# A change to a kernel

A Trainium2 kernel in Tile for eight cores. Each change is traced through the code before it is run; then its result is given, and at the end why.

## The inputs

From the reference program:

~~~python
D_MODEL = 1024
BATCH = 1
SEQ = 512
DEPTH = 1
MIX_WIDTH = 512
RG_BLOCKS = 8
RG_BLOCK = MIX_WIDTH // RG_BLOCKS
RG_C = 8.0
CONV_WIDTH = 4
SB_HEADS = 8
SB_HEAD_DIM = MIX_WIDTH // SB_HEADS
Q_BLOCK = 128
HG_HEADS = 4
HG_KEY_DIM = MIX_WIDTH // HG_HEADS
HG_VAL_DIM = MIX_WIDTH // HG_HEADS
HG_CHUNK = 64
D_FF = 4 * D_MODEL
N_BRANCH = 3
N_NORMS = 4
EPS = 1e-6
LB_FLOOR = 1e-30
IN_WIDTHS = (MIX_WIDTH,) * 8 + (D_MODEL,) * 3
D_IN = 8 * MIX_WIDTH + 3 * D_MODEL
kernel_name = "hybrid_rglru_stickbreak_hgrn2_trunk"
_drawn_inputs = setup_float32
def setup_float32(seed: int = 0) -> dict:
    key = jax.random.key(0)
    ks = jax.random.split(key, 20)
    f32 = jnp.float32
    nrm = lambda k, s: jax.random.normal(k, s, f32)
    x = nrm(ks[0], (BATCH, SEQ, D_MODEL))
    ln_gains = 1.0 + 0.02 * nrm(ks[1], (DEPTH, N_NORMS, D_MODEL))
    w_in = nrm(ks[2], (DEPTH, D_MODEL, D_IN)) * D_MODEL ** -0.5
    conv_w = nrm(ks[3], (DEPTH, CONV_WIDTH, MIX_WIDTH)) * CONV_WIDTH ** -0.5
    conv_b = 0.01 * nrm(ks[4], (DEPTH, MIX_WIDTH))
    rg_w_a = nrm(ks[5], (DEPTH, RG_BLOCKS, RG_BLOCK, RG_BLOCK)) * RG_BLOCK ** -0.5
    rg_b_a = 0.01 * nrm(ks[6], (DEPTH, MIX_WIDTH))
    rg_w_x = nrm(ks[7], (DEPTH, RG_BLOCKS, RG_BLOCK, RG_BLOCK)) * RG_BLOCK ** -0.5
    rg_b_x = 0.01 * nrm(ks[8], (DEPTH, MIX_WIDTH))
    u = jax.random.uniform(ks[9], (DEPTH, MIX_WIDTH), f32, minval=0.9, maxval=0.999)
    p = u ** (1.0 / RG_C)
    rg_lambda = jnp.log(p) - jnp.log1p(-p)
    lb_logits = 0.1 * nrm(ks[10], (DEPTH, MIX_WIDTH))
    hgrn_norm = 1.0 + 0.02 * nrm(ks[11], (DEPTH, HG_VAL_DIM))
    w_branch = nrm(ks[12], (DEPTH, N_BRANCH, MIX_WIDTH, D_MODEL)) * MIX_WIDTH ** -0.5
    w_out = nrm(ks[13], (DEPTH, D_MODEL, D_MODEL)) * D_MODEL ** -0.5
    w_up = nrm(ks[14], (DEPTH, D_MODEL, D_FF)) * D_MODEL ** -0.5
    w_down = nrm(ks[15], (DEPTH, D_FF, D_MODEL)) * D_FF ** -0.5
    return {"x": x, "ln_gains": ln_gains, "w_in": w_in, "conv_w": conv_w, "conv_b": conv_b,
            "rg_w_a": rg_w_a, "rg_b_a": rg_b_a, "rg_w_x": rg_w_x, "rg_b_x": rg_b_x,
            "rg_lambda": rg_lambda, "lb_logits": lb_logits, "hgrn_norm": hgrn_norm,
            "w_branch": w_branch, "w_out": w_out, "w_up": w_up, "w_down": w_down}
def setup_float32(seed=0):
    import zlib
    import numpy as np
    out = dict(_drawn_inputs(seed))
    spreads = {}
    factors = {}
    for name, (base, spread) in spreads.items():
        noise = np.random.default_rng([zlib.crc32(name.encode()), seed]).standard_normal(out[name].shape)
        drawn = base * np.exp(spread * noise) if base else spread * noise
        out[name] = __import__('jax').numpy.asarray(drawn.astype(out[name].dtype))
    for name, factor in factors.items():
        out[name] = (out[name] * factor).astype(out[name].dtype)
    return out
def setup_inputs():
    return {k: jnp.asarray(v).astype(jnp.bfloat16) for k, v in setup_float32(0).items()}
~~~

## The kernel

This version passes the check below.

~~~python
import math
from concourse import mybir
import concourse.bass as bass
from concourse.masks import make_identity
from concourse.libnrt import PhysicalAddress, logical_to_physical_core_id
from concourse.kernels.custom_comms.operand import get_peer_info
bf = mybir.dt.bfloat16
f32 = mybir.dt.float32
AF = mybir.ActivationFunctionType
ALU = mybir.AluOpType
G8 = [list(range(8))]
ALLC = ("core_a", "core_b", "hbm")
def input_shard_spec():
    return {
        "w_up": (None, None, ALLC),
        "w_down": (None, ALLC, None),
        "conv_w": (None, None, ALLC),
        "conv_b": (None, ALLC),
        "rg_w_a": (None, ALLC, None, None),
        "rg_w_x": (None, ALLC, None, None),
        "rg_b_a": (None, ALLC),
        "rg_b_x": (None, ALLC),
        "rg_lambda": (None, ALLC),
        "hgrn_norm": (None, "hbm"),
    }
def kernel(tc, ins, outs):
    nc = tc.nc
    out = outs[0]
    ds = bass.ds
    V, S, P, T = nc.vector, nc.scalar, nc.gpsimd, nc.tensor
    x = ins["x"][0]
    w_in = ins["w_in"][0]
    with tc.sbuf_pool(name="sb", bufs=1) as sb, tc.psum_pool(name="ps", bufs=7) as pp, \
            tc.psum_pool(name="acc", bufs=1) as pa, \
            tc.manual_schedule(engines={mybir.EngineType.PE, mybir.EngineType.Activation, mybir.EngineType.Pool, mybir.EngineType.DVE}):
        def ps(shape, dt=f32):
            return pp.tile(shape, dt, name="bank")
        xb = [sb.tile([128, 1024], bf, name=f"xin{b}") for b in range(4)]
        lam = sb.tile([128, 1], bf, name="lam")
        g0r = sb.tile([8, 128], bf, name="g0r")
        with nc.allow_non_contiguous_dma(reason="small per-channel vectors"):
            for h in range(2):
                nc.gpsimd.dma_start(out=lam[h * 64:(h + 1) * 64, :],
                                    in_=ins["rg_lambda"][0].rearrange("(p o) -> p o", o=1))
        nc.gpsimd.dma_start(out=g0r[:], in_=ins["ln_gains"][0, 0].rearrange("(k p) -> k p", p=128))
        def xload(b):
            nc.sync.dma_start(out=xb[b][:], in_=x[b * 128:(b + 1) * 128, :])
        for b in range(4):
            xload(b)
        pid = nc.partition_id()
        win = sb.tile([128, 8, 1024], bf, name="win", tag="big16")
        head = pid // 2
        def wload(eng, c0, n, off):
            eng.dma_start(out=win[:, :, c0:c0 + n],
                          in_=w_in[:, ds(off, n)].rearrange("(k p) n -> p k n", p=128))
        cw = sb.tile([64, 4], bf, name="cw")
        cb = sb.tile([128, 1], bf, name="cb")
        bax = sb.tile([128, 2], bf, name="bax")
        hgn = sb.tile([128, 1], bf, name="hgn")
        wax = sb.tile([128, 128], bf, name="wax")
        wload(nc.sync, 0, 64, pid * 64 + 2560)
        wload(nc.sync, 64, 64, pid * 64 + 2048)
        cols = [(128, 1536), (192, None), (320, 512), (384, 1024), (448, 0), (512, 3584)]
        cols += [(576 + hc * 192 + c * 64, 4096 + c * 1024 + hc * 512) for hc in range(2) for c in range(3)]
        def col(src):
            return src.rearrange("(p o) -> p o", o=1)
        lo, hi = slice(0, 64), slice(64, 128)
        small_loads = [(cw[:], ins["conv_w"][0].rearrange("k p -> p k")), (hgn[hi, :], col(ins["hgrn_norm"][0])), (cb[lo, :], col(ins["conv_b"][0])),
                       (cb[hi, :], col(ins["conv_b"][0]))]
        for h in (lo, hi):
            small_loads += [(wax[h, 0:64], ins["rg_w_a"][0, 0]), (wax[h, 64:128], ins["rg_w_x"][0, 0])]
        for h in (lo, hi):
            small_loads += [(bax[h, 0:1], col(ins["rg_b_a"][0])), (bax[h, 1:2], col(ins["rg_b_x"][0]))]
        with nc.allow_non_contiguous_dma(reason="small per-channel vectors"):
            for (c0, off), (dst, src) in zip(cols, small_loads):
                if off is None:
                    wload(nc.sync, c0, 128, head * 128 + 3072)
                else:
                    wload(nc.sync, c0, 64, pid * 64 + off)
                nc.sync.dma_start(out=dst, in_=src)
        wb = sb.tile([128, 3, 4, 1024], bf, name="wb", tag="big24")
        wo = sb.tile([128, 8, 1024], bf, name="wo")
        xo = sb.tile([128, 512], bf, name="xo")
        gb = sb.tile([128, 2, 512], bf, name="gb")
        g3 = sb.tile([128, 256], bf, name="g3")
        def wbload(br):
            nc.sync.dma_start(out=wb[:, br], in_=ins["w_branch"][0, br].rearrange("(j p) n -> p j n", p=128))
        wbload(0)
        wbload(1)
        wbload(2)
        for h in range(2):
            nc.sync.dma_start(out=xo[h * 64:(h + 1) * 64, :], in_=x[ds(pid * 64, 64), h * 512:(h + 1) * 512])
            nc.sync.dma_start(out=gb[h * 64:(h + 1) * 64],
                              in_=ins["ln_gains"][0, 1:3, h * 512:(h + 1) * 512][None].to_broadcast([64, 2, 512]))
        for q in range(4):
            nc.sync.dma_start(out=g3[q * 32:(q + 1) * 32],
                              in_=ins["ln_gains"][0, 3:4, q * 256:(q + 1) * 256].to_broadcast([32, 256]))
        def woload(h):
            nc.sync.dma_start(out=wo[:, :, h * 512:(h + 1) * 512],
                              in_=ins["w_out"][0].rearrange("(k p) n -> p k n", p=128)[:, :, h * 512:(h + 1) * 512])
        woload(0)
        zerom = sb.tile([128, 512], bf, name="zerom")
        V.memset(zerom[:], 0.0)
        nhalf = sb.tile([128, 1], f32, name="nhalf")
        V.memset(nhalf[:], -0.5)
        euler = sb.tile([128, 1], f32, name="euler")
        V.memset(euler[:], math.exp(-1.0))
        ident = sb.tile([128, 128], bf, name="ident")
        make_identity(nc, ident[:])
        negm = sb.tile([128, 128], bf, name="negm")
        P.affine_select(out=negm[:], in_=zerom[:, 0:128], pattern=[[-1, 128]], compare_op=ALU.is_gt, fill=-1e30,
                        base=0, channel_multiplier=1)
        onesm = sb.tile([128, 128], bf, name="onesm")
        V.memset(onesm[:], 1.0)
        masks = sb.tile([128, 6, 32], bf, name="masks")
        V.memset(masks[0:32, 1:6, :], 0.0)
        A3 = sb.tile([128, 4, 128], bf, name="A3")
        V.memset(A3[:], 0.0)
        epst = sb.tile([128, 1], f32, name="epst")
        V.memset(epst[:], 1e-6)
        warm = ps([128, 512])
        for _ in range(10):
            T.matmul(warm[:], zerom[:, 0:128], zerom[:], start=True, stop=True)
        dsg = sb.tile([128, 1], f32, name="dsg")
        S.activation(out=dsg[:], in_=onesm[:, 0:1], func=AF.Ln)
        hT = sb.tile([128, 8, 512], bf, name="hT", tag="big8")
        fqps = ps([128, 512])
        vi = sb.tile([128, 4, 192], bf, name="vi")
        invs, tps = {}, {}
        g0f = sb.tile([128, 8], f32, name="g0f")
        g0p = ps([128, 8], bf)
        T.transpose(g0p[:], g0r[:], ident[0:8, 0:8])
        lamf = sb.tile([128, 1], f32, name="lamf")
        la = sb.tile([128, 1], f32, name="la")
        NA = 2
        def square(b):
            junk = sb.tile([128, 1024], bf, name="junk", bufs=2)
            ssq = sb.tile([128, 2], f32, name=f"ssq{b}")
            inv = sb.tile([128, 1], f32, name=f"inv{b}")
            if b < 2:
                S.activation(out=junk[:, 0:512], in_=xb[b][:, 0:512], func=AF.Square, accum_out=ssq[:, 0:1])
                V.scalar_tensor_tensor(out=junk[:, 512:1024], in0=xb[b][:, 512:1024], scalar=1.0,
                                       in1=xb[b][:, 512:1024], op0=ALU.mult, op1=ALU.mult, accum_out=ssq[:, 1:2])
                P.tensor_scalar(out=inv[:], in0=ssq[:, 0:1], scalar1=ssq[:, 1:2], scalar2=1024e-6, op0=ALU.add,
                                op1=ALU.add)
            else:
                S.activation(out=junk[:], in_=xb[b][:], func=AF.Square, accum_out=ssq[:, 0:1])
                P.tensor_scalar(out=inv[:], in0=ssq[:, 0:1], scalar1=1.0, scalar2=1024e-6, op0=ALU.mult, op1=ALU.add)
            P.tensor_tensor(out=inv[:], in0=inv[:], in1=nhalf[:], op=ALU.pow)
            invs[b] = inv
        def xscale(b):
            xs = sb.tile([128, 1024], bf, name="xs", bufs=2)
            V.tensor_scalar(out=xs[:], in0=xb[b][:], scalar1=invs[b][:], scalar2=None, op0=ALU.mult)
            tp = [ps([128, NA, 128], bf), ps([128, 8 - NA, 128], bf)]
            for k in range(8):
                T.transpose(tp[0][:, k, :] if k < NA else tp[1][:, k - NA, :], xs[:, k * 128:(k + 1) * 128], ident[:])
            tps[b] = tp
        def evac(b):
            t = slice(b * 128, (b + 1) * 128)
            for k in range(NA):
                S.activation(out=hT[:, k, t], in_=tps[b][0][:, k, :], func=AF.Copy, scale=g0f[:, k:k + 1])
            V.tensor_tensor(out=hT[:, NA:8, t], in0=tps[b][1][:],
                            in1=g0f[:, NA:8, None].to_broadcast([128, 8 - NA, 128]), op=ALU.mult)
        def fq(b):
            t = slice(b * 128, (b + 1) * 128)
            for k in range(8):
                T.matmul(fqps[:, t], win[:, k, 0:128], hT[:, k, t], start=(k == 0), stop=(k == 7))
        def vv(b):
            t = slice(b * 128, (b + 1) * 128)
            for k in range(8):
                T.matmul(vps[b // 2][:, b % 2, :], hT[:, k, t], win[:, k, 128:320], start=(k == 0), stop=(k == 7))
        def proj(c0):
            p_ = ps([128, 512])
            for k in range(8):
                T.matmul(p_[:], win[:, k, c0:c0 + 128], hT[:, k, :], start=(k == 0), stop=(k == 7))
            return p_
        square(0)
        square(1)
        square(2)
        xscale(0)
        V.tensor_scalar(out=g0f[:], in0=g0p[:], scalar1=32.0, scalar2=None, op0=ALU.mult)
        xscale(1)
        evac(0)
        S.activation(out=la[:], in_=lam[:], func=AF.Abs)
        P.tensor_tensor(out=la[:], in0=euler[:], in1=la[:], op=ALU.pow)
        square(3)
        fq(0)
        xscale(2)
        evac(1)
        S.activation(out=la[:], in_=la[:], func=AF.Ln, bias=1.0)
        S.activation(out=dsg[:], in_=zerom[:, 0:1], func=AF.Sigmoid)
        fq(1)
        xscale(3)
        evac(2)
        evac(3)
        V.tensor_copy(out=lamf[:], in_=lam[:])
        gsc = sb.tile([128, 1], f32, name="gsc")
        V.memset(gsc[0:64, :], 1.0)
        V.tensor_copy(out=gsc[64:128, :], in_=hgn[64:128, :])
        xr = sb.tile([128, 515], bf, name="xr")
        V.memset(xr[:, 0:3], 0.0)
        cwf = sb.tile([64, 4], f32, name="cwf")
        V.tensor_copy(out=cwf[:], in_=cw[:])
        dg = sb.tile([64, 4, 64], bf, name="dg")
        for k in range(4):
            V.tensor_scalar(out=dg[:, k, :], in0=ident[0:64, 0:64], scalar1=cwf[:, k:k + 1], scalar2=None,
                            op0=ALU.mult)
        pair = sb.tile([128, 128], f32, name="pair")
        quad = sb.tile([128, 128], f32, name="quad")
        for t_, w in ((pair, 64), (quad, 32)):
            for o in range(0, 128, w):
                V.tensor_copy(out=t_[o:o + w].rearrange("p (a b) -> p a b", b=w),
                              in_=ident[o:o + w, None, o:o + w].to_broadcast([w, 128 // w, w]))
        vps = [ps([128, 2, 192])]
        vv(0)
        fq(2)
        vv(1)
        fq(3)
        P.tensor_copy(out=masks[0:32, 0, :], in_=ident[0:32, 0:32])
        for i in range(5):
            m = 1 << i
            v = masks[0:32, 1 + i, :].rearrange("p (n two m) -> p n two m", two=2, m=m)[:, :, 1, :]
            o = onesm[0:32, 0:32].rearrange("p (n two m) -> p n two m", two=2, m=m)[:, :, 1, :]
            n = 32 // (2 * m)
            P.affine_select(out=v, in_=o, pattern=[[-2 * m, n], [0, m]], compare_op=ALU.is_ge, fill=0.0,
                            base=0, channel_multiplier=1)
            P.affine_select(out=v, in_=v, pattern=[[2 * m, n], [0, m]], compare_op=ALU.is_gt, fill=0.0,
                            base=m, channel_multiplier=-1)
        for q in range(1, 4):
            P.tensor_copy(out=masks[q * 32:(q + 1) * 32], in_=masks[0:32])
        sf = sb.tile([128, 512], f32, name="sf")[lo]
        S.activation(out=sf, in_=fqps[lo, :], func=AF.Sigmoid)
        kk = sb.tile([128, 512], bf, name="kk")[lo]
        S.activation(out=kk, in_=fqps[lo, :], func=AF.Sigmoid, scale=-1.0)
        sq = sb.tile([128, 512], bf, name="sq")
        S.activation(out=sq[hi, :], in_=fqps[hi, :], func=AF.Sigmoid)
        Es = {1: sb.tile([128, 512], f32, name="E1")[lo]}
        V.tensor_scalar(out=Es[1][:], in0=sf, scalar1=1e-30, scalar2=None, op0=ALU.add)
        for m in (1, 2, 4, 8, 16, 32, 64):
            Es[2 * m] = sb.tile([128, 256 // m], f32, name=f"E{2 * m}")[lo]
            Ev = Es[m][:].rearrange("p (n two) -> p n two", two=2)
            V.tensor_tensor(out=Es[2 * m][:], in0=Ev[:, :, 0], in1=Ev[:, :, 1], op=ALU.mult)
        qq = sb.tile([128, 512], bf, name="qq")[lo]
        V.tensor_tensor(out=qq, in0=fqps[hi, :], in1=sq[hi, :], op=ALU.mult)
        Qr = sb.tile([128, 512], f32, name="Qr")[lo]
        V.tensor_tensor(out=Qr, in0=qq, in1=Es[1][:], op=ALU.mult)
        Kr = sb.tile([128, 512], f32, name="Kr")[lo]
        P.tensor_copy(out=Kr, in_=kk)
        qkps = proj(320)
        rgps = proj(448)
        Lt = {}
        def level(m):
            L = sb.tile([128, 512], bf, name=f"L{m}")[lo]
            Lt[m] = L
            Lv = L[:].rearrange("p (n two m) -> p n two m", two=2, m=m)
            Qv = Qr[:].rearrange("p (n two m) -> p n two m", two=2, m=m)
            Kv = Kr[:].rearrange("p (n two m) -> p n two m", two=2, m=m)
            P.tensor_copy(out=Lv[:, :, 0, :], in_=Kv[:, :, 0, :])
            V.tensor_copy(out=Lv[:, :, 1, :], in_=Qv[:, :, 1, :])
            if m < 256:
                n = 512 // (2 * m)
                Ev = Es[m][:].rearrange("p (n two) -> p n two", two=2)
                V.tensor_tensor(out=Qv[:, :, 1, :], in0=Qv[:, :, 1, :],
                                in1=Ev[:, :, 0:1].to_broadcast([64, n, m]), op=ALU.mult)
                P.tensor_tensor(out=Kv[:, :, 0, :], in0=Kv[:, :, 0, :],
                                                    in1=Ev[:, :, 1:2].to_broadcast([64, n, m]), op=ALU.mult)
        ya = sb.tile([64, 1, 512], bf, name="ya")
        oo = sb.tile([128, 1, 512], bf, name="oo")
        ybo = sb.tile([128, 1, 512], bf, name="ybo")
        gt = sb.tile([128, 8, 192], bf, name="gt")
        gr = sb.tile([128, 8, 192], bf, name="gr")
        yar = sb.tile([64, 8, 1, 64], bf, name="yar")
        oor = sb.tile([128, 8, 1, 64], bf, name="oor")
        ybor = sb.tile([128, 8, 1, 64], bf, name="ybor")
        coll = tc.collective(replica_groups=G8, shared_outs=[gr[:], yar[:], oor[:], ybor[:]], sems=4, stream="a")
        cc = coll.__enter__()
        def a2a(i, dst, src, pat="R p c S f -> S p R c f"):
            inc = cc.remote_dma_broadcast_einops(dst[:], src, remote_sem=cc.sems[i], rearrange=pat)
            cc.wait_inc(cc.sems[i], inc, acquire=[dst[:]])
        gps = {}
        def gate(i):
            gp = ps([128, 2, 192])
            for si in range(2):
                t0 = (2 * i + si) * 64
                for k in range(8):
                    for hc in range(2):
                        T.matmul(gp[hc * 64:(hc + 1) * 64, si, :], hT[:, k, t0:t0 + 64],
                                 win[:, k, 576 + hc * 192:768 + hc * 192], start=(k == 0), stop=(k == 7))
            gps[i] = gp
        def gate_out(i, eng=P):
            tg = sb.tile([128, 2, 192], f32, name="tg", bufs=2)
            S.activation(out=tg[:], in_=gps[i][:], func=AF.Tanh, scale=0.5)
            eng.tensor_scalar(out=gt[:, 2 * i:2 * i + 2, :], in0=tg[:], scalar1=0.5, scalar2=0.5, op0=ALU.mult,
                              op1=ALU.add)
        qT = sb.tile([64, 512], bf, name="qT")
        kT = sb.tile([64, 512], bf, name="kT")
        S.activation(out=qT[:], in_=qkps[0:64, :], func=AF.Copy, scale=0.125)
        S.copy(out=kT[:], in_=qkps[64:128, :])
        chunks = [(512, [(3, 0)]), (512, [(2, 0), (0, 384)]), (256, [(1, 0)])]
        wts = {}
        prs = {tb: sb.tile([128, 128 * (tb + 1) + 1], bf, name=f"pr{tb}") for tb in range(4)}
        for tb in range(4):
            V.memset(prs[tb][:, 128 * (tb + 1):], 1.0)
        def attn_z(ci):
            w, parts = chunks[ci]
            zp = ps([128, w])
            for tb, off in parts:
                n = 128 * (tb + 1)
                T.matmul(zp[:, off:off + n], qT[:, tb * 128:(tb + 1) * 128], kT[:, 0:n], start=True, stop=True,
                         skip_group_check=True)
                T.matmul(zp[:, off + n - 128:off + n], ident[:], negm[:], start=False, stop=True,
                         skip_group_check=True)
            return zp
        def attn_sig(ci, zp):
            w, parts = chunks[ci]
            keep = sb.tile([128, w], f32, name=f"keep{ci}", tag=f"keep{ci}")
            S.activation(out=keep[:], in_=zp[:], func=AF.Sigmoid, scale=-1.0)
            sz = sb.tile([128, w], bf, name=f"sz{ci}")
            S.activation(out=sz[:], in_=zp[:], func=AF.Sigmoid)
            return keep, sz
        def attn_w(ci, keep, sz):
            for tb, off in chunks[ci][1]:
                n = 128 * (tb + 1)
                kv = keep[:, off:off + n][:, ::-1]
                V.tensor_tensor_scan(out=prs[tb][:, 0:n][:, ::-1], data0=kv, data1=kv, initial=1.0,
                                     op0=ALU.mult, op1=ALU.min)
                wt = sb.tile([128, n], bf, name=f"wt{tb}")
                V.tensor_tensor(out=wt[:], in0=sz[:, off:off + n], in1=prs[tb][:, 1:n + 1], op=ALU.mult)
                wts[tb] = wt
        z0 = attn_z(0)
        z1 = attn_z(1)
        z2 = attn_z(2)
        level(1)
        cbf = sb.tile([128, 1], f32, name="cbf")
        V.tensor_copy(out=cbf[:], in_=cb[:])
        lm = sb.tile([128, 1], f32, name="lm")
        V.tensor_scalar(out=lm[:], in0=lamf[:], scalar1=-1.0, scalar2=0.0, op0=ALU.mult, op1=ALU.max)
        cneg = sb.tile([128, 1], f32, name="cneg")
        V.tensor_scalar(out=cneg[:], in0=lm[:], scalar1=la[:], scalar2=-8.0, op0=ALU.add, op1=ALU.mult)
        S.activation(out=xr[:, 3:515], in_=rgps[:], func=AF.Copy, scale=gsc[:])
        sg = sb.tile([128, 512], bf, name="sg")
        S.activation(out=sg[64:128, :], in_=rgps[64:128, :], func=AF.Sigmoid)
        level(2)
        sz0 = attn_sig(0, z0)
        cps = ps([128, 256])
        for k in range(4):
            for h in range(2):
                T.matmul(cps[h * 64:(h + 1) * 64, :], dg[:, k, :], xr[0:64, h * 256 + k:h * 256 + k + 256],
                         start=(k == 0), stop=(k == 3))
        xc = sb.tile([128, 256], bf, name="xc")
        S.activation(out=xc[:], in_=cps[:], func=AF.Identity, bias=cbf[:])
        level(4)
        baxf = sb.tile([128, 2], f32, name="baxf")
        V.tensor_copy(out=baxf[:], in_=bax[:])
        level(8)
        gate(0)
        rps = ps([128, 2, 256])
        for h in range(2):
            hs = slice(h * 64, (h + 1) * 64)
            for i in range(2):
                T.matmul(rps[hs, i, :], wax[hs, i * 64:(i + 1) * 64], xc[hs, :], start=True, stop=True)
        vps.append(ps([128, 2, 192]))
        vv(2)
        vv(3)
        sz1 = attn_sig(1, z1)
        def small(sc, i, lt, rt):
            for tb in range(4):
                for q in range(4):
                    t = slice(tb * 128 + q * 32, tb * 128 + q * 32 + 32)
                    T.matmul(sc[q * 32:(q + 1) * 32, i, tb, :], lt[:, t], rt[:, t], start=True, stop=True,
                             tile_position=(0, q * 32), skip_group_check=True)
        Am = sb.tile([128, 6, 4, 32], bf, name="Am")
        def masked(sc, i0, n):
            V.tensor_tensor(out=Am[:, i0:i0 + n], in0=sc[:],
                            in1=masks[:, i0:i0 + n, None, :].to_broadcast([128, n, 4, 32]), op=ALU.mult)
        sca = ps([128, 4, 4, 32])
        small(sca, 0, kk, qq)
        for i in range(3):
            small(sca, 1 + i, Lt[1 << i], Lt[1 << i])
        level(16)
        scb = ps([128, 2, 4, 32])
        small(scb, 0, Lt[8], Lt[8])
        small(scb, 1, Lt[16], Lt[16])
        attn_w(0, *sz0)
        level(32)
        masked(sca, 0, 4)
        ri = sb.tile([128, 2, 256], f32, name="ri", tag="sf")
        for i in range(2):
            S.activation(out=ri[:, i, :], in_=rps[:, i, :], func=AF.Sigmoid, bias=baxf[:, i:i + 1])
        gate_out(0)
        sz2 = attn_sig(2, z2)
        level(64)
        level(128)
        level(256)
        th = sb.tile([128, 256], f32, name="th")
        S.activation(out=th[:], in_=ri[:, 0, :], func=AF.Tanh, scale=cneg[:])
        a = sb.tile([128, 256], f32, name="a")
        S.activation(out=a[:], in_=ri[:, 0, :], func=AF.Exp, scale=cneg[:])
        ix = sb.tile([128, 256], f32, name="ix")
        a2 = sb.tile([128, 256], f32, name="a2")
        S.activation(out=a2[:], in_=a[:], func=AF.Square)
        P.tensor_tensor(out=ix[:], in0=ri[:, 1, :], in1=xc[:], op=ALU.mult)
        for i in range(2):
            S.copy(out=vi[:, 2 * i:2 * i + 2, :], in_=vps[i][:])
        gate(1)
        gate(2)
        V.scalar_tensor_tensor(out=a2[:], in0=a2[:], scalar=1.0, in1=th[:], op0=ALU.add, op1=ALU.mult)
        V.tensor_scalar(out=a2[:], in0=a2[:], scalar1=-1.0, scalar2=0.0, op0=ALU.mult, op1=ALU.max)
        masked(scb, 4, 2)
        A2 = sb.tile([128, 2, 4, 32], bf, name="A2")
        P.tensor_tensor(out=A2[:], in0=Am[:, 0:2], in1=Am[:, 2:4], op=ALU.add)
        P.tensor_tensor(out=A2[:], in0=A2[:], in1=Am[:, 4:6], op=ALU.add)
        for q in range(4):
            qs = slice(q * 32, q * 32 + 32)
            P.tensor_tensor(out=A3[qs, :, qs], in0=A2[qs, 0], in1=A2[qs, 1], op=ALU.add)
        attn_w(1, *sz1)
        attn_w(2, *sz2)
        sc67 = ps([128, 4, 96])
        for tb in range(4):
            t0 = tb * 128
            T.matmul(sc67[0:64, tb, 32:96], Lt[64][:, t0:t0 + 64], Lt[64][:, t0 + 64:t0 + 128], start=True, stop=True,
                     skip_group_check=True)
            for j in range(2):
                T.matmul(sc67[j * 64:j * 64 + 32, tb, 0:32], Lt[32][:, t0 + j * 64:t0 + j * 64 + 32],
                         Lt[32][:, t0 + j * 64 + 32:t0 + j * 64 + 64], start=True, stop=True,
                         tile_position=(0, j * 64), skip_group_check=True)
        sc8 = ps([128, 2, 128])
        for j in range(2):
            T.matmul(sc8[:, j, :], Lt[128][:, 2 * j * 128:(2 * j + 1) * 128],
                     Lt[128][:, (2 * j + 1) * 128:(2 * j + 2) * 128], start=True, stop=True)
        sc9 = ps([128, 2, 256])
        for j in range(2):
            T.matmul(sc9[:, j, :], Lt[256][:, j * 128:(j + 1) * 128], Lt[256][:, 256:512], start=True, stop=True)
        gate_out(1)
        mu = sb.tile([128, 256], f32, name="mu")
        sqn = sb.tile([128, 256], f32, name="sqn")
        S.activation(out=sqn[:], in_=a2[:], func=AF.Sqrt)
        S.activation(out=dsg[:], in_=zerom[:, 0:1], func=AF.Tanh)
        S.copy(out=A3[0:64, :, 64:128], in_=sc67[0:64, :, 32:96])
        for j in range(2):
            S.copy(out=A3[j * 64:j * 64 + 32, :, j * 64 + 32:j * 64 + 64], in_=sc67[j * 64:j * 64 + 32, :, 0:32])
        A6 = sb.tile([128, 256], bf, name="A6")
        S.copy(out=A6[:], in_=sc8[:].rearrange("p b t -> p (b t)"))
        A7 = sb.tile([128, 512], bf, name="A7")
        S.copy(out=A7[:], in_=sc9[:].rearrange("p b t -> p (b t)"))
        P.tensor_tensor(out=mu[:], in0=sqn[:], in1=ix[:], op=ALU.mult)
        P.tensor_tensor(out=ybo[hi, 0, :], in0=xr[64:128, 3:515], in1=sg[64:128, :], op=ALU.mult)
        gate_out(2)
        wT = sb.tile([128, 10, 128], bf, name="wT")
        order = [(3, s) for s in range(4)] + [(2, s) for s in range(3)] + [(0, 0)] + [(1, s) for s in range(2)]
        where = {p: i for i, p in enumerate(order)}
        def attn_t(lo, hi, eng):
            wtp = ps([128, hi - lo, 128], bf)
            for i in range(lo, hi):
                tb, s_ = order[i]
                T.transpose(wtp[:, i - lo, :], wts[tb][:, s_ * 128:(s_ + 1) * 128], ident[:])
            eng(out=wT[:, lo:hi, :], in_=wtp[:])
        attn_t(0, 4, S.copy)
        gate(3)
        gate_out(3)
        attn_t(4, 10, V.tensor_copy)
        ops = pa.tile([128, 512], f32, name="ops")
        def av(A, col, sblk, tblk, start=False):
            T.matmul(ops[:, tblk * 128:(tblk + 1) * 128], vi[:, sblk, 64:192], A[:, col:col + 128],
                     start=start, stop=True, skip_group_check=True)
        for b in range(4):
            av(A3[:, b, :], 0, b, b, start=(b == 0))
        av(A6, 0, 0, 1)
        av(A6, 128, 2, 3)
        for j in range(2):
            for tb in range(2):
                av(A7, j * 256 + tb * 128, j, 2 + tb)
        V.tensor_copy(out=mu[0:64, 0:1], in_=ix[0:64, 0:1])
        hs0 = sb.tile([128, 256], f32, name="hs0")
        V.tensor_tensor_scan(out=hs0[0:64, :], data0=a[0:64, :], data1=mu[0:64, :], initial=0.0, op0=ALU.mult,
                             op1=ALU.add)
        car = sb.tile([128, 1], f32, name="car")
        V.tensor_copy(out=car[64:128, :], in_=hs0[0:64, 255:256])
        S.copy(out=oo[:, 0, :], in_=ops[:])
        a2a(3, oor, oo[:].rearrange("p c (s f) -> p c s f", s=8))
        for i, cp in ((1, S.copy), (0, V.tensor_copy)):
            ybp = ps([128, 256])
            for tb in (2 * i + 1, 2 * i):
                for s_ in range(tb + 1):
                    T.matmul(ybp[:, (tb % 2) * 128:(tb % 2) * 128 + 128], vi[:, s_, 0:128], wT[:, where[(tb, s_)], :],
                             start=(s_ == 0), stop=(s_ == tb))
            cp(out=ybo[lo, 0, i * 256:(i + 1) * 256], in_=ybp[lo, :])
        S.copy(out=ya[:, 0, 0:256], in_=hs0[0:64, :])
        V.tensor_tensor_scan(out=ya[:, 0, 256:512], data0=a[64:128, :], data1=mu[64:128, :], initial=car[64:128, :],
                             op0=ALU.mult, op1=ALU.add)
        a2a(1, ybor, ybo[:].rearrange("p c (s f) -> p c s f", s=8))
        a2a(2, yar, ya[:].rearrange("p c (s f) -> p c s f", s=8))
        a2a(0, gr, gt[:], "R p S f -> S p R f")
        coll.__exit__(None, None, None)
        wu = sb.tile([128, 8, 512], bf, name="wu")
        wd = sb.tile([128, 4, 1024], bf, name="wd")
        S.activation(out=dsg[:], in_=epst[:], func=AF.Sqrt)
        S.copy(out=wo[0:64, 0, 512:513], in_=ya[:, 0, 511:512])
        S.copy(out=wu[0:64, 0, 0:1], in_=ya[:, 0, 511:512])
        woload(1)
        nc.sync.dma_start(out=wu[:], in_=ins["w_up"][0].rearrange("(k p) n -> p k n", p=128))
        warm = ps([128, 512])
        for _ in range(9):
            T.matmul(warm[:], zerom[:, 0:128], zerom[:], start=True, stop=True)
        st = sb.tile([128, 3], f32, name="st")
        def jk(w=512):
            t_ = sb.tile([128, 512], bf, name="jk", tag="junk", bufs=2)
            return t_[:, 0:w]
        yKb = sb.tile([128, 4, 64], bf, name="yKb")
        yKg = sb.tile([128, 4, 64], bf, name="yKg")
        yKa = sb.tile([128, 4, 64], bf, name="yKa")
        def regroup(k_, r_, engs):
            rv = r_.rearrange("p (j two) c f -> p two (j c) f", two=2)
            engs[0](out=k_[lo], in_=rv[:, 0])
            engs[1](out=k_[hi], in_=rv[:, 1])
        osum = sb.tile([128, 4, 64], f32, name="osum")
        orv = oor[:].rearrange("p (j two) c f -> p two (j c) f", two=2)
        V.tensor_tensor(out=osum[:], in0=orv[:, 0], in1=orv[:, 1], op=ALU.add)
        regroup(yKb, ybor[lo], (V.tensor_copy, V.tensor_copy))
        osq = sb.tile([128, 4, 64], bf, name="osq")
        V.tensor_tensor(out=osq[:], in0=osum[:], in1=osum[:], op=ALU.mult)
        rin = sb.tile([128, 2], f32, name="rin")
        regroup(yKa, yar[:], (S.copy, S.copy))
        regroup(yKg, ybor[hi], (V.tensor_copy, V.tensor_copy))
        def prod(tag, a_, b_):
            t_ = sb.tile([128, 512], f32, name=f"pr_{tag}", tag=tag)
            P.tensor_tensor(out=t_[:], in0=a_, in1=b_, op=ALU.mult)
            return t_
        g12 = prod("Qr", gb[:, 0], gb[:, 1])
        xg2 = prod("Kr", xo[:], gb[:, 1])
        def gview(c):
            return gr[:, :, c * 64:(c + 1) * 64]
        def branch(br, src, mid=None):
            bp = ps([128, 8, 64])
            for j in range(4):
                if mid and j == 1:
                    mid()
                for h in range(2):
                    T.matmul(bp[h * 64:(h + 1) * 64].rearrange("p r f -> p (r f)"), src[:, j, :],
                             wb[:, br, j, h * 512:(h + 1) * 512], start=(j == 0), stop=(j == 3))
            return bp
        nps = ps([128, 2])
        def head_sums():
            for j in range(2):
                for h in range(2):
                    T.matmul(nps[h * 64:(h + 1) * 64, j:j + 1], osq[:, 2 * j + h, :], onesm[:, 0:1],
                             start=True, stop=True)
        bpb = branch(1, yKb, head_sums)
        S.activation(out=rin[:], in_=nps[:], func=AF.Sqrt, scale=1.0 / 128, bias=epst[:])
        V.reciprocal(out=rin[:], in_=rin[:])
        rhi = sb.tile([128, 2], bf, name="rhi")
        rlo = sb.tile([128, 2], bf, name="rlo")
        V.tensor_copy(out=rhi[:], in_=rin[:])
        V.tensor_tensor(out=rlo[:], in0=rin[:], in1=rhi[:], op=ALU.subtract)
        og = sb.tile([128, 4, 64], f32, name="og")
        V.tensor_tensor(out=og[:], in0=osum[:], in1=yKg[:], op=ALU.mult)
        rbp = ps([128, 4, 64])
        def rb():
            for j in range(2):
                for n, r_ in enumerate((rhi, rlo)):
                    for h in range(2):
                        T.matmul(rbp[h * 64:(h + 1) * 64, 2 * j:2 * j + 2, :].rearrange("p a f -> p (a f)"),
                                 r_[:, j:j + 1].to_broadcast([128, 64]), ident[:], start=(n == 0), stop=(n == 1))
        bpa = branch(0, yKa, rb)
        mT = sb.tile([128, 4, 128], bf, name="mT")
        mtps = [ps([128, 2, 128]) for _ in range(2)]
        gb_ = [sb.tile([128, 8, 64], bf, name=f"gbr{c}", tag=f"L{1 << c}") for c in range(3)]
        def mul(c, i, src):
            rs = slice(i * 4, i * 4 + 4)
            V.tensor_tensor(out=gb_[c][:, rs], in0=src, in1=gview(c)[:, rs], op=ALU.mult)
        def tr(c, i):
            for k in range(2):
                for h in range(2):
                    T.matmul(mtps[i][h * 64:(h + 1) * 64, k, :], gb_[c][:, i * 4 + 2 * k + h, :], ident[:],
                             start=(c == 1 and k == 0), stop=True, skip_group_check=True)
        mul(1, 0, bpb[:, 0:4])
        tr(1, 0)
        yc = sb.tile([128, 4, 64], bf, name="yc")
        V.tensor_tensor(out=yc[:], in0=og[:], in1=rbp[:], op=ALU.mult)
        mul(1, 1, bpb[:, 4:8])
        for i in range(2):
            mul(0, i, bpa[:, i * 4:i * 4 + 4])
        bpc = [ps([128, 4, 64]) for _ in range(2)]
        for i in range(2):
            for j in range(4):
                for h in range(2):
                    T.matmul(bpc[i][h * 64:(h + 1) * 64].rearrange("p r f -> p (r f)"), yc[:, j, :],
                             wb[:, 2, j, h * 512 + i * 256:h * 512 + i * 256 + 256], start=(j == 0), stop=(j == 3))
            mul(2, i, bpc[i][:])
            if i == 0:
                tr(1, 1)
        tr(0, 0)
        tr(2, 0)
        tr(0, 1)
        tr(2, 1)
        S.copy(out=mT[:, 0:2, :], in_=mtps[0][:])
        V.tensor_copy(out=mT[:, 2:4, :], in_=mtps[1][:])
        splits = [slice(0, 192), slice(192, 384), slice(384, 512)]
        o12 = sb.tile([128, 512], f32, name="o12", tag="E1")
        o_ps = []
        for cs in splits:
            o_ps.append(ps([128, cs.stop - cs.start]))
        for ch in range(2):
          for cs, op_ in zip(splits, o_ps):
            for cc_ in (2 * ch, 2 * ch + 1):
                for hc in range(2):
                    for h in range(2):
                        T.matmul(op_[h * 64:(h + 1) * 64, :], mT[:, cc_, hc * 64:(hc + 1) * 64],
                                 wo[:, hc * 4 + cc_, h * 512 + cs.start:h * 512 + cs.stop],
                                 start=(cc_ == 0 and hc == 0), stop=(cc_ == 3 and hc == 1))
        for i, cs in enumerate(splits):
            S.activation(out=jk(cs.stop - cs.start), in_=o_ps[i][:], func=AF.Square, accum_out=st[:, i:i + 1])
            V.tensor_tensor(out=o12[:, cs], in0=o_ps[i][:], in1=g12[:, cs], op=ALU.mult)
        warm = ps([128, 512])
        def keep_warm(n, b_=None):
            for _ in range(n):
                T.matmul((b_ or warm)[:], zerom[:, 0:128], zerom[:], start=True, stop=True)
        stp = ps([128, 1])
        for i in range(3):
            T.matmul(stp[:], pair[:], st[:, i:i + 1], start=(i == 0), stop=(i == 2))
        keep_warm(4)
        r1 = sb.tile([128, 1], f32, name="r1")
        S.activation(out=r1[:], in_=stp[:], func=AF.Sqrt, scale=1.0 / 1024, bias=epst[:])
        V.reciprocal(out=r1[:], in_=r1[:])
        xh = sb.tile([128, 512], bf, name="xh")
        kcs = [(0, 1), (1, 2), (2, 4)]
        h2T = [sb.tile([128, 2, c1 - c0, 64], bf, name=f"h2T{c0}") for c0, c1 in kcs]
        ha = [sb.tile([128, 8, 2 * (c1 - c0), 64], bf, name=f"ha{c0}") for c0, c1 in kcs]
        with tc.collective(replica_groups=G8, shared_outs=[t_[:] for t_ in ha], sems=3, stream="b") as cc:
            for i, (c0, c1) in enumerate(kcs):
                cs = slice(c0 * 128, c1 * 128)
                V.scalar_tensor_tensor(out=xh[:, cs], in0=o12[:, cs], scalar=r1[:], in1=xg2[:, cs], op0=ALU.mult,
                                       op1=ALU.add)
                tp = ps([128, c1 - c0, 2, 64], bf)
                for c in range(c0, c1):
                    T.transpose(tp[:, c - c0].rearrange("p h f -> p (h f)"), xh[:, c * 128:(c + 1) * 128], ident[:])
                S.copy(out=h2T[i][:].rearrange("p h c f -> p c h f"), in_=tp[:])
                inc = cc.remote_dma_broadcast_einops(ha[i][:], h2T[i][:].rearrange("p h c f -> p (h c) f"),
                                                     remote_sem=cc.sems[i], repeat="R p k f -> S p R k f")
                cc.wait_inc(cc.sems[i], inc, acquire=[ha[i][:]])
        keep_warm(4)
        og1 = sb.tile([128, 512], f32, name="og1", tag="keep0")
        x1 = sb.tile([128, 512], f32, name="x1", tag="keep1")
        for i, cs in enumerate(splits):
            V.tensor_tensor(out=og1[:, cs], in0=o_ps[i][:], in1=gb[:, 0, cs], op=ALU.mult)
        V.scalar_tensor_tensor(out=x1[:], in0=og1[:], scalar=r1[:], in1=xo[:], op0=ALU.mult, op1=ALU.add)
        n2 = sb.tile([128, 1], f32, name="n2")
        S.activation(out=jk(), in_=x1[:], func=AF.Square, accum_out=n2[:])
        S.copy(out=wd[:, 0, 0:1], in_=x1[:, 0:1])
        nc.sync.dma_start(out=wd[:], in_=ins["w_down"][0].rearrange("(k p) n -> p k n", p=128))
        u = sb.tile([128, 4, 512], bf, name="u")
        ups = [ps([128, 512]) for _ in range(4)]
        def up(i):
            c0, c1 = kcs[i]
            for c in range(4):
                for j in range(2 * (c1 - c0)):
                    k = (j // (c1 - c0)) * 4 + c0 + j % (c1 - c0)
                    T.matmul(ups[c][:].rearrange("p (r f) -> p r f", r=8), wu[:, k, c * 128:(c + 1) * 128],
                             ha[i][:, :, j, :], start=(i == 0 and j == 0), stop=(c1 == 4 and j == 2 * (c1 - c0) - 1))
        up(0)
        up(1)
        n2p = ps([128, 1])
        T.matmul(n2p[:], pair[:], n2[:], start=True, stop=True)
        r2s = sb.tile([128, 1], f32, name="r2s")
        V.tensor_scalar(out=r2s[:], in0=n2p[:], scalar1=1.0 / 1024, scalar2=1e-6, op0=ALU.mult, op1=ALU.add)
        V.reciprocal(out=r2s[:], in_=r2s[:])
        up(2)
        for c in range(4):
            rl = sb.tile([128, 512], bf, name="rl", bufs=2)
            S.activation(out=rl[:], in_=ups[c][:], func=AF.Relu)
            V.tensor_tensor(out=u[:, c, :], in0=rl[:], in1=rl[:], op=ALU.mult)
        x1q = [sb.tile([128, 256], f32, name=f"x1q{i}") for i in range(2)]
        r2q = [sb.tile([128, 1], f32, name=f"r2q{i}") for i in range(2)]
        for hf in range(2):
            for q in range(4):
                P.tensor_copy(out=r2q[hf][q * 32:(q + 1) * 32, :],
                              in_=r2s[(q // 2) * 64 + hf * 32:(q // 2) * 64 + hf * 32 + 32, :])
                P.tensor_copy(out=x1q[hf][q * 32:(q + 1) * 32, :],
                              in_=x1[(q // 2) * 64 + hf * 32:(q // 2) * 64 + hf * 32 + 32,
                                     (q % 2) * 256:(q % 2) * 256 + 256])
        dd_ = sb.tile([128, 2, 8, 256], bf, name="dd", tag="big8")
        dd = [dd_[:, 0]]
        dd1 = [dd_[:, 1].rearrange("p r f -> p (r f)")[:, i * 1024:(i + 1) * 1024].rearrange("p (r f) -> p r f", r=8)
               for i in range(2)]
        dr_ = sb.tile([128, 2, 8, 256], bf, name="dr", tag="big16")
        dr = [dr_[:, 0]]
        dr1 = [dr_[:, 1].rearrange("p r f -> p (r f)")[:, i * 1024:(i + 1) * 1024].rearrange("p (r f) -> p r f", r=8)
               for i in range(2)]
        yo = [sb.tile([128, 256], bf, name=f"yo{i}") for i in range(2)]
        yall_ = sb.tile([128, 2, 8, 256], bf, name="yall", tag="big24")
        yall = [yall_[:, i] for i in range(2)]
        V.memset(yall_[:], 0.0)
        with tc.collective(replica_groups=G8, shared_outs=[dr_[:], yall_[:]], sems=5, stream="c") as cc:
            def send(i, rows, dst, src):
                inc = cc.remote_dma_broadcast_einops(dst[rows], src[rows], remote_sem=cc.sems[i],
                                                     rearrange="R p S f -> S p R f")
                cc.wait_inc(cc.sems[i], inc, acquire=[dst[rows]])
            for grp in ((0, 1), (2,), (3,)):
                dps = {s2: ps([128, 2, 256]) for s2 in grp}
                for c in range(4):
                    for s2 in grp:
                        for si in range(2):
                            t0 = (s2 * 2 + si) * 64
                            for q in range(4):
                                T.matmul(dps[s2][q * 32:(q + 1) * 32, si, :], u[:, c, t0:t0 + 32],
                                         wd[:, c, q * 256:(q + 1) * 256], start=(c == 0 and si == 0),
                                         stop=(c == 3), tile_position=(0, q * 32), skip_group_check=True)
                for s2 in grp:
                    (V.tensor_copy if s2 % 2 else S.copy)(out=dd[0][:, 2 * s2:2 * s2 + 2, :], in_=dps[s2][:])
            send(0, slice(0, 128), dr[0], dd[0])
            halves = (slice(0, 64), slice(64, 128))
            wdv = [wd[:, c, :].rearrange("p (a q n f) -> p n q a f", a=2, q=2, n=2) for c in range(4)]
            for pp_ in range(2):
                for g in range(4):
                    dp = [ps([128, 2, 128]) for _ in range(2)]
                    for c in range(4):
                        for hi in range(2):
                            t0 = (2 * g + hi) * 64 + 32
                            for q in range(2):
                                T.matmul(dp[hi][hi * 64 + q * 32:hi * 64 + (q + 1) * 32], u[:, c, t0:t0 + 32],
                                         wdv[c][:, pp_, q], start=(c == 0),
                                         stop=(c == 3), tile_position=(0, hi * 64 + q * 32))
                    for hi, cp in enumerate((S.copy, V.tensor_copy)):
                        for a in range(2):
                            cp(out=dd1[pp_][halves[a], 2 * g + hi, :], in_=dp[hi][halves[hi], a, :])
                send(1 + pp_, slice(0, 128), dr1[pp_], dd1[pp_])
            s3 = [sb.tile([128, 1 + hf], f32, name=f"s3{hf}") for hf in range(2)]
            yt = [sb.tile([128, 256], f32, name=f"yt{hf}") for hf in range(2)]
            def reduce(src, w):
                mp = ps([128, w])
                for r in range(8):
                    T.matmul(mp[:], ident[:], src[:, r, :], start=(r == 0), stop=(r == 7))
                return mp
            def squares(hf, pc, mp):
                w = mp.shape[1]
                cs = slice(pc * w, (pc + 1) * w)
                S.activation(out=jk(w), in_=mp[:], func=AF.Square, scale=r2q[hf][:], accum_out=s3[hf][:, pc:pc + 1])
                V.scalar_tensor_tensor(out=yt[hf][:, cs], in0=mp[:], scalar=r2q[hf][:], in1=g3[:, cs],
                                       op0=ALU.mult, op1=ALU.mult)
            def gather(hf):
                for arm in tc.SwitchCoreId([mybir.EngineType.Pool], n=256):
                    rank = arm.logical % 8
                    node = arm.node_id_4
                    root = PhysicalAddress.from_phys(logical_to_physical_core_id(arm.logical - rank, node), node_id=node)
                    peer = get_peer_info(arm.pa, root)
                    cc.remote_dma(yall[hf][:, rank, :], yo[hf][:], remote_sem=cc.sems[3 + hf], pid=root.pnc,
                                  routing_id=root.rid, dma_engine_mask=peer.peer_dma_mask)
                    if rank == 0:
                        inc = 0
                        for r in range(8):
                            src = PhysicalAddress.from_phys(logical_to_physical_core_id(arm.logical + r, node),
                                                            node_id=node)
                            inc += get_peer_info(src, root).peer_dma_mask.bit_count()
                        cc.wait_inc(cc.sems[3 + hf], inc, acquire=[yall[hf]])
            def norm(hf):
                p3 = ps([128, 1])
                for pc in range(1 + hf):
                    T.matmul(p3[:], quad[:], s3[hf][:, pc:pc + 1], start=(pc == 0), stop=(pc == hf))
                r3 = sb.tile([128, 1], f32, name=f"r3{hf}")
                S.activation(out=r3[:], in_=p3[:], func=AF.Sqrt, scale=1.0 / 1024, bias=epst[:])
                V.reciprocal(out=r3[:], in_=r3[:])
                V.scalar_tensor_tensor(out=yo[hf][:], in0=yt[hf][:], scalar=r3[:], in1=x1q[hf][:], op0=ALU.mult,
                                       op1=ALU.add)
                gather(hf)
            mp0 = reduce(dr[0], 256)
            squares(0, 0, mp0)
            mp1 = reduce(dr1[0], 128)
            norm(0)
            squares(1, 0, mp1)
            mp2 = reduce(dr1[1], 128)
            squares(1, 1, mp2)
            norm(1)
        for hf in range(2):
            for q in range(4):
                (nc.sync if q % 2 else nc.scalar).dma_start(
                    out=out[0].rearrange("(r h f) (q c) -> h q f r c", r=8, h=2, q=4)[hf, q],
                    in_=yall[hf][q * 32:(q + 1) * 32])
~~~

## The check

Each version is built for the chip and then run in the instruction-level simulator with its race detector on. The run must end, and the outputs must be finite and agree with the reference within bounds. A version can fail by a data race, a semaphore race, a deadlock, NaN or inf, wrong values, a read of memory that it has not written, or a refusal by the build. The simulator fills memory that was never written with NaN and refuses most reads of bytes that still belong to an earlier tile. Tile gives a tile its slot at its first write; tiles of one tag take their slots in the order in which the code first writes them, while other ready work may be reordered; a deadlock over slots is found when the kernel is built.

## Change 1, to the kernel above

~~~diff
--- before.py
+++ after.py
@@ -92,9 +92,8 @@
             nc.sync.dma_start(out=xo[h * 64:(h + 1) * 64, :], in_=x[ds(pid * 64, 64), h * 512:(h + 1) * 512])
             nc.sync.dma_start(out=gb[h * 64:(h + 1) * 64],
                               in_=ins["ln_gains"][0, 1:3, h * 512:(h + 1) * 512][None].to_broadcast([64, 2, 512]))
-        for q in range(4):
-            nc.sync.dma_start(out=g3[q * 32:(q + 1) * 32],
-                              in_=ins["ln_gains"][0, 3:4, q * 256:(q + 1) * 256].to_broadcast([32, 256]))
+        nc.sync.dma_start(out=g3[:].rearrange("(f q) c -> f q c", q=4),
+                          in_=ins["ln_gains"][0, 3].rearrange("(q c) -> q c", q=4)[None].to_broadcast([32, 4, 256]))
         def woload(h):
             nc.sync.dma_start(out=wo[:, :, h * 512:(h + 1) * 512],
                               in_=ins["w_out"][0].rearrange("(k p) n -> p k n", p=128)[:, :, h * 512:(h + 1) * 512])
@@ -207,10 +206,18 @@
                             op0=ALU.mult)
         pair = sb.tile([128, 128], f32, name="pair")
         quad = sb.tile([128, 128], f32, name="quad")
-        for t_, w in ((pair, 64), (quad, 32)):
+        perm = sb.tile([128, 128], bf, name="perm")
+        q4 = sb.tile([128, 32], f32, name="q4")
+        for t_, w in ((pair, 64),):
             for o in range(0, 128, w):
                 V.tensor_copy(out=t_[o:o + w].rearrange("p (a b) -> p a b", b=w),
                               in_=ident[o:o + w, None, o:o + w].to_broadcast([w, 128 // w, w]))
+        tokr = sb.tile([128, 2, 128], f32, name="tokr")
+        V.tensor_copy(out=tokr[:].rearrange("p h (f q) -> p (h f) q", q=4),
+                      in_=pair[:, 0:64, None].to_broadcast([128, 64, 4]))
+        V.tensor_reduce(out=q4[:], in_=ident[:].rearrange("p (f q) -> p f q", q=4), axis=mybir.AxisListType.X, op=ALU.add)
+        V.tensor_copy(out=quad[:].rearrange("p (f q) -> p f q", q=4), in_=q4[:, :, None].to_broadcast([128, 32, 4]))
+        V.tensor_copy(out=perm[:].rearrange("p (f q) -> p f q", q=4), in_=ident[:].rearrange("p (q f) -> p f q", q=4))
         vps = [ps([128, 2, 192])]
         vv(0)
         fq(2)
@@ -659,25 +666,24 @@
                              ha[i][:, :, j, :], start=(i == 0 and j == 0), stop=(c1 == 4 and j == 2 * (c1 - c0) - 1))
         up(0)
         up(1)
-        n2p = ps([128, 1])
-        T.matmul(n2p[:], pair[:], n2[:], start=True, stop=True)
-        r2s = sb.tile([128, 1], f32, name="r2s")
+        n2p = ps([128, 2])
+        for hf in range(2):
+            T.matmul(n2p[:, hf:hf + 1], tokr[:, hf, :], n2[:],
+                     start=True, stop=True)
+        r2s = sb.tile([128, 2], f32, name="r2s")
         V.tensor_scalar(out=r2s[:], in0=n2p[:], scalar1=1.0 / 1024, scalar2=1e-6, op0=ALU.mult, op1=ALU.add)
         V.reciprocal(out=r2s[:], in_=r2s[:])
+        r2q = [r2s[:, hf:hf + 1] for hf in range(2)]
         up(2)
         for c in range(4):
             rl = sb.tile([128, 512], bf, name="rl", bufs=2)
             S.activation(out=rl[:], in_=ups[c][:], func=AF.Relu)
             V.tensor_tensor(out=u[:, c, :], in0=rl[:], in1=rl[:], op=ALU.mult)
         x1q = [sb.tile([128, 256], f32, name=f"x1q{i}") for i in range(2)]
-        r2q = [sb.tile([128, 1], f32, name=f"r2q{i}") for i in range(2)]
         for hf in range(2):
-            for q in range(4):
-                P.tensor_copy(out=r2q[hf][q * 32:(q + 1) * 32, :],
-                              in_=r2s[(q // 2) * 64 + hf * 32:(q // 2) * 64 + hf * 32 + 32, :])
-                P.tensor_copy(out=x1q[hf][q * 32:(q + 1) * 32, :],
-                              in_=x1[(q // 2) * 64 + hf * 32:(q // 2) * 64 + hf * 32 + 32,
-                                     (q % 2) * 256:(q % 2) * 256 + 256])
+            for a in range(2):
+                nc.sync.dma_start(out=x1q[hf][:].rearrange("(f a b) c -> a f b c", a=2, b=2)[a],
+                                  in_=x1[a * 64 + hf * 32:a * 64 + hf * 32 + 32, :].rearrange("f (b c) -> f b c", b=2))
         dd_ = sb.tile([128, 2, 8, 256], bf, name="dd", tag="big8")
         dd = [dd_[:, 0]]
         dd1 = [dd_[:, 1].rearrange("p r f -> p (r f)")[:, i * 1024:(i + 1) * 1024].rearrange("p (r f) -> p r f", r=8)
@@ -729,13 +735,13 @@
             def reduce(src, w):
                 mp = ps([128, w])
                 for r in range(8):
-                    T.matmul(mp[:], ident[:], src[:, r, :], start=(r == 0), stop=(r == 7))
+                    T.matmul(mp[:], perm[:], src[:, r, :], start=(r == 0), stop=(r == 7))
                 return mp
             def squares(hf, pc, mp):
                 w = mp.shape[1]
                 cs = slice(pc * w, (pc + 1) * w)
-                S.activation(out=jk(w), in_=mp[:], func=AF.Square, scale=r2q[hf][:], accum_out=s3[hf][:, pc:pc + 1])
-                V.scalar_tensor_tensor(out=yt[hf][:, cs], in0=mp[:], scalar=r2q[hf][:], in1=g3[:, cs],
+                S.activation(out=jk(w), in_=mp[:], func=AF.Square, scale=r2q[hf], accum_out=s3[hf][:, pc:pc + 1])
+                V.scalar_tensor_tensor(out=yt[hf][:, cs], in0=mp[:], scalar=r2q[hf], in1=g3[:, cs],
                                        op0=ALU.mult, op1=ALU.mult)
             def gather(hf):
                 for arm in tc.SwitchCoreId([mybir.EngineType.Pool], n=256):
@@ -770,8 +776,7 @@
             mp2 = reduce(dr1[1], 128)
             squares(1, 1, mp2)
             norm(1)
+        ov = out[0].rearrange("t d -> (t d)").rearrange("(r h p c) -> h p r c", r=8, h=2, c=256)
         for hf in range(2):
-            for q in range(4):
-                (nc.sync if q % 2 else nc.scalar).dma_start(
-                    out=out[0].rearrange("(r h f) (q c) -> h q f r c", r=8, h=2, q=4)[hf, q],
-                    in_=yall[hf][q * 32:(q + 1) * 32])
+            for i, eng in enumerate((nc.sync, nc.scalar)):
+                eng.dma_start(out=ov[hf, :, 4 * i:4 * i + 4], in_=yall[hf][:, 4 * i:4 * i + 4])
~~~

### Trace

1. The diff in order.
 - `g3` load: four DMAs become one, with destination `g3[:].rearrange("(f q) c -> f q c", q=4)`.
 - Constants: new `perm` (bf16), `q4` and `tokr` (f32); `quad` is rebuilt and `pair` keeps its loop.
 - `n2p` and `r2s` grow to two columns; `r2q` becomes two slices of `r2s`.
 - `x1q`: sixteen Pool copies, counting the `r2q` ones, become four sync DMAs with destination `"(f a b) c -> a f b c"` indexed by `[a]`.
 - `reduce`: `ident` becomes `perm`.
 - `squares`: `r2q[hf]` is passed without `[:]`.
 - Output: eight DMAs become four through `ov`.

2. Does the new row order agree everywhere? The old partition was q*32+f and the new one is f*4+q. `perm[p, f*4+q] = ident[p, q*32+f]`, so the product with `lhsT=perm` puts source row q*32+f on row f*4+q. For row 0 the source is 0; for row 5 (f=1, q=1) it is 33; for row 127 it is 127. This is a permutation with exact ones, and `perm` and `src` are both bf16. It closes at the `perm` copy line.

3. Does `quad` still sum four rows of one token? `q4[p,f]` adds `ident[p,4f..4f+3]`, which is 1 when p//4 == f. Broadcasting over q gives `quad[p,m] = 1` when p//4 == m//4. Rows 4 to 7 are the four column quarters of token f=1. The reduction is along the free axis on VectorE with f32 output, and `q4` is written before `quad` reads it. No fault.

4. Does `tokr` select the right tokens? `pair[p,b]` for b in 0..63 is 1 when p%64 == b. `tokr` viewed as `p (h f) q` has h step 128 and f step 4, which merge into 64 groups of step 4. Thus `tokr[p,hf,4f+q] = 1` when p%64 == hf*32+f. For hf=1, f=31 the rows summed are 63 and 127, the two halves of token 63. Every column of the matrix is written.

5. Do the two `start=True` matmuls into one `n2p` bank harm each other? The second clears the written-bits over the bank, but the Trainium skill's PSUM page states that only bits are cleared, not data. Column 0 receives no later accumulation. `tensor_scalar` then reads both columns, both written. `r2s[:, hf:hf+1]` is a [128,1] f32 operand in SBUF, legal as `scale` and `scalar`. Closed.

6. Space: `tokr` adds 1024 bytes per partition, `perm` 256, `q4` 128, and `r2s` and the old `r2q` about cancel. Growth is about 1.4 KiB; the large tiles (`win`, `wb`, `wo`, `hT`, `wu`, `wd`, `ha`, `xin`) and the rest come to roughly 200 KiB against about 208 usable. No bank tag gains a tile: `n2p` is still one bank.

7. Output view. Flat index = r*65536 + h*32768 + p*256 + c. With p = 4f+q this is token r*64+h*32+f, column q*256+c. For r=7, h=1, p=127, c=255 it is 524287, the last element of 512*1024. The SBUF side is `yall[hf][:, 4i:4i+4]`, a plain 128-partition operand. The four writes cover r 0 to 3 and 4 to 7 for each h, with no overlap. Correct.

8. Source side of the `g3` load: `[None].to_broadcast([32, 4, 256])` gives for (f,q,c) the gain q*256+c, which is what row 4f+q needs. Shapes match.

9. Destination side of the `g3` load. `g3` is an SBUF tile [128,256]. The view has dims f (step 4 rows, count 32), q (step 1 row, count 4) and c (step 1, count 256). The q dim is not leading and steps whole partitions. Can it fold into f? The source has f step 0 and q step 256, which do not fold. Whether the builder splits it into separate transfers is left out of the printed lines.

10. What does a non-leading partition step do? The Trainium skill's DMA page, in its rules for kernel authors, names this shape (`(k p) f -> p k f`): it builds and runs, but the DGE takes the partition from dim 0 only and applies later steps inside that partition's row, so the data lands in unrelated bytes. The exemption is a destination walked through a shape register, which these lines do not ask for. With that rule, f=0 writes q=0 to partition 0, bytes 0 to 511 of `g3`, and q=1..3 to the following 1536 bytes of partition 0, belonging to other tiles. Partition 4 is next. Partitions 1, 2 and 3 of `g3` receive nothing.

11. Does the same hold for `x1q`? `x1q[hf][:].rearrange("(f a b) c -> a f b c", a=2, b=2)[a]` has f step 4 rows, b step 1 row, c step 1. Here b cannot fold into f, since f*4 + b with b in 0..1 leaves gaps. For a=0, f=0 the written rows should be 0 and 1; for a=1, f=31 they should be 126 and 127. Under the rule in step 10, b=1 lands 1024 bytes further on partitions 0 and 126, past the end of `x1q`, and rows 1 and 127 stay unwritten. The source `x1[...]` keeps one leading partition dim with b and c inside the row, so it is sound.

12. Who else writes those rows? The four old `g3` DMAs and the Pool copies into `x1q` are removed, and no memset covers either tile. The first reader is `squares(0, 0, mp0)`, whose `in1=g3[:, cs]` covers all 128 partitions; `norm` follows with `in1=x1q[hf][:]`. Under step 10, three rows of every four in `g3` are unwritten at that read.

13. Could flat indexing hold instead? If the simulator walks whole-row steps as partition moves, rows 4f+q and 4f+2a+b are covered exactly once and all values agree. The Trainium skill speaks of the chip, not of the simulator. The lines close neither reading, but the stated rule goes against the code.

14. Ordering of the moved work: `x1q` DMAs read `x1` after its `scalar_tensor_tensor`, and Tile tracks both sides; `x1` has no later writer. The Pool copies had no hand-written waits to lose.

15. Weighing. Arithmetic, layout, banks, output and space hold. The exposed places are the two SBUF destinations with a partition step outside dim 0. By the stated rule they leave most of `g3` unwritten and spill past the tile, so the forecast is a bad access: spilled bytes or a read of unwritten rows in `squares`. Flat addressing in the simulator would let the version pass, and that remains a substantial possibility.

Verdict before the run: it reads memory that it has not written, or goes out of bounds (chance of passing: 50 in 100).

### Result

The version read memory that it had not written, or went out of bounds.

~~~text
concourse.bass_interp.WorkerFailure: Worker process crashed during simulation: 1 (exit code 1), 2 (exit code 1), 3 (exit code 1), 4 (exit code 1), 5 (exit code 1), 6 (exit code 1), 7 (exit code 1), 8 (exit code 1)
Worker 1 raised ValueError: g3_161: access pattern [[1024, 32], [1, 1024]] at element offset 0, with 2-byte elements, spans bytes [0, 2048) of each partition, counted from the tensor's first byte there, but the tensor's bytes there are [0, 512). On trn2 a run past the end does not wrap into the next partition: it lands on whatever is allocated after the tensor in the same one. Keep the access inside the tensor, or allocate one tensor that covers the whole range
(The other workers' errors are in this exception's `raised`, and on stderr.)
~~~

## Trying a fix

Step 10 found this for `g3`: the 512-byte row and its 1536 bytes of spill are the message's 2048, with q and c folded into 1024 elements. Step 11 names the same slip in `x1q`. Each transfer needs its only partition step in dim 0.

~~~diff
--- before.py
+++ after.py
@@ -93,6 +93,7 @@
             nc.sync.dma_start(out=gb[h * 64:(h + 1) * 64],
                               in_=ins["ln_gains"][0, 1:3, h * 512:(h + 1) * 512][None].to_broadcast([64, 2, 512]))
-        nc.sync.dma_start(out=g3[:].rearrange("(f q) c -> f q c", q=4),
-                          in_=ins["ln_gains"][0, 3].rearrange("(q c) -> q c", q=4)[None].to_broadcast([32, 4, 256]))
+        for q in range(4):
+            nc.sync.dma_start(out=g3[:].rearrange("(f q) c -> q f c", q=4)[q],
+                              in_=ins["ln_gains"][0, 3:4, q * 256:(q + 1) * 256].to_broadcast([32, 256]))
         def woload(h):
             nc.sync.dma_start(out=wo[:, :, h * 512:(h + 1) * 512],
@@ -682,7 +683,8 @@
         x1q = [sb.tile([128, 256], f32, name=f"x1q{i}") for i in range(2)]
         for hf in range(2):
-            for a in range(2):
-                nc.sync.dma_start(out=x1q[hf][:].rearrange("(f a b) c -> a f b c", a=2, b=2)[a],
-                                  in_=x1[a * 64 + hf * 32:a * 64 + hf * 32 + 32, :].rearrange("f (b c) -> f b c", b=2))
+            for q in range(4):
+                nc.sync.dma_start(out=x1q[hf][:].rearrange("(f q) c -> q f c", q=4)[q],
+                                  in_=x1[(q // 2) * 64 + hf * 32:(q // 2) * 64 + hf * 32 + 32,
+                                         (q % 2) * 256:(q % 2) * 256 + 256])
         dd_ = sb.tile([128, 2, 8, 256], bf, name="dd", tag="big8")
         dd = [dd_[:, 0]]
~~~

Each destination becomes 32 rows of step 4 in dim 0 and one run of 256 elements inside its row. The four values of q cover rows 4f+q once each, in `g3` and in both `x1q` tiles, with no added space. The refused pattern already had dim 0 step 1024, and only its run was objected to. The risk is in later new lines, such as the output view or `n2p`, which the first refusal may have hidden. Chance of passing: 88 in 100.

The patched version passed the check.

The run confirms that the check accepts destinations stepping four rows in dim 0 and that the outputs agree; the patched version was not run on a chip. The patch cures the addressing. It gives up the single `g3` load, which is four DMAs again, and the `x1q` loads go from four DMAs to eight. The new row order, `perm`, `tokr` and the output view stay. The `x1q` hunk was not tested alone.

## Why change 1 failed

The Trainium skill's DMA page gives the deciding rule: the DGE takes an SBUF operand's partition from dim 0 only, and a later step moves inside that partition. Before the change each `g3` DMA and each Pool copy into `x1q` wrote a plain block of 32 partitions, so no later dim crossed rows. By that page a chip is harmed too: bytes outside the tile are overwritten, and the rows of `g3` with q from 1 to 3, like the rows of `x1q` with b of 1, get nothing.

The trace in hindsight. The forecast was right, and steps 9 and 10 decided it. Step 13's open doubt is settled: the simulator does not read the later step as a move to another partition. The printed error does not name step 11's parallel fault in `x1q`; the patched version rewrites it as well.

Step 9 left open whether the builder splits the transfer; the message shows q and c merged, not split.

To carry over. When several DMAs into partition blocks of an SBUF tile are merged through a rearranged view, check that only dim 0 of the SBUF side steps partitions; a later dim stepping a row runs past the tile in the same partition.
